# Two-layer transformer trunk: GLA, forgetting attention, memory attention and convolved gated FFN

A Trainium2 kernel in Tile, and a series of changes to it. Each change is traced through the code, then its result is given.

The kernel streams weight panels from DRAM in units of two 128-row chunks and splits each into a high and a low F32R part. It multiplies them on TensorE into PSUM accumulators, and for chosen units `proj_seven` computes a pair of panels with seven block products instead of eight. Work that follows a projection (turning a panel through DRAM, convolution, gating, splitting into `m` or `h`) is queued with `later`, and `passed()`, called as units are loaded, issues each step when its count runs out. The feed-forward block runs its 44 hidden blocks in the three parts of `PARTS`: up panels fill entries of `m`, then the down panels of that part add into `x`. The framework derives semaphores and slot waits from the order in which the code issues accesses, so the count at which a step is issued decides which value its readers see.

## The inputs

The reference program's inputs, by name, type and shape:

~~~text
x: float32 [1, 256, 2048]
mem: float32 [1, 256, 2048]
norm_mix: float32 [2, 2048]
norm_ffn: float32 [2, 2048]
norm_mem: float32 [2048]
norm_final: float32 [2048]
mem_w_kv: float32 [2, 2048, 1024]
gla_w_in: float32 [1, 2048, 5648]
gla_w_gate_up: float32 [1, 16, 1024]
gla_b_gate: float32 [1, 1024]
gla_norm: float32 [1, 1536]
gla_w_out: float32 [1, 2048, 2048]
fox_kv_norm: float32 [2048]
fox_w_kv: float32 [2048, 3084]
fox_b_f: float32 [12]
fox_w_in: float32 [1, 2048, 2048]
fox_w_out: float32 [1, 2048, 2048]
ffn_w_up: float32 [2, 2048, 11264]
ffn_conv_w: float32 [2, 3, 11264]
ffn_conv_b: float32 [2, 11264]
ffn_w_down: float32 [2, 5632, 2048]
~~~

## The kernel

This version passes the check below. Parts that the changes do not touch are left out, as marked.

~~~python
import math
from contextlib import ExitStack
import numpy as np
import concourse.bacc as bacc
import concourse.bass as bass
import concourse.tile as tile
from concourse import mybir
from concourse._compat import with_exitstack
from concourse.bass_utils import run_bass_kernel_spmd
F32 = mybir.dt.float32
F32R = mybir.dt.float32r
I32 = mybir.dt.int32
AF = mybir.ActivationFunctionType
ALU = mybir.AluOpType
PSUM = bass.MemoryType.PSUM
P = 128
T = 256
D = 2048
KC = D // P
HID = 5632
EPS = 1e-6
GLA_H, DK, DV = 4, 256, 384
FOX_H, HD = 12, 128
MEM_H = 4
RANK = 16
TAU = 16.0
BIG = 1e30
PARTS = ((0, 16), (16, 32), (32, 44))
LEVELS = (64, 16, 4)
VERSIONS = ((0, 48), (48, 32), (80, 16))
NVER = 96
NUNIT = 1024
AHEAD = 300
SEVEN = ((3, 5), (3, 5, 7))
LAST = ()
SPREAD = [128 * q + 32 * k + i for k in range(4) for i in range(32) for q in range(4)]
WARM = 8
RING = {"raw": 5, "whi": 4, "wlo": 4}
SCRATCH = 4096
FV_PARTS = ((0, 376), (376, 764), (764, 1152), (1152, 1536))
G_Q, G_K, G_V = 0, 1024, 2048
G_R = G_V + GLA_H * DV
G_OG = G_R + RANK
G_MQ = G_OG + GLA_H * DV
F_K, F_V, F_L = 0, 1536, 3072
def _panels():
    full = list(range(KC))
    out = []
    def tm(key, w, c0, n, kcs=full, more=()):
        out.append((key, w, kcs, [(c0, n), *more], 2))
    def turned(key, w, blocks, kcs=full):
        out.append((key, w, kcs, [(blocks, 512)], 2))
    def four(key, w, c0, kcs=full):
        turned(key, w, [c0 + k * P for k in range(4)], kcs)
# ... lines 55 to 64 left out
    def ffn(l):
        for p, (lo, hi) in enumerate(PARTS):
            for j in range(lo, hi, 2):
                turned(("up", l, j), ("ffn_w_up", l), [c + k * P for c in (0, HID) for k in (j, j + 1)])
            for f in range(4):
                four(("down", l, p, f), ("ffn_w_down", l), f * 512, list(range(lo, hi)))
# ... lines 71 to 73 left out
    for j in range(3):
        four(("fk", j), ("fox_w_kv", None), F_K + j * 512)
    for j, (lo, hi) in enumerate(FV_PARTS):
        more = [] if j else [(F_L, FOX_H)]
        tm(("fv", j), ("fox_w_kv", None), F_V + lo, hi - lo, more=more)
# ... lines 79 to 85 left out
def _layout():
    where, off = {}, 0
    for key, _, kcs, cols, per in _panels():
        n = sum(c[1] for c in cols)
        units = []
        for u in range(0, len(kcs), per):
            units.append((off, kcs[u : u + per], n))
            off += P * per * n
        where[key] = units
    return where, off
_GAINS = ("mix0", "mix1", "ffn0", "ffn1", "mem", "kv")
C_GAIN = {g: i * KC for i, g in enumerate(_GAINS)}
G_N = len(_GAINS) * KC
C_GN = 0
C_BG = C_GN + 12
C_BF = C_BG + 8
C_N = C_BF + 1
M_ID, M_ONE, M_SCAN, M_LVL = 0, 128, 256, 512
M_FOX = M_LVL + NVER * len(LEVELS)
M_N = M_FOX + T
@with_exitstack
def _trunk(ctx: ExitStack, tc: tile.TileContext, xt, xtok, memt, wp, wgu, gns, gfin, cnv, par, msk, out):
    nc = tc.nc
    where, _ = _layout()
    V, S, TE = nc.vector, nc.scalar, nc.tensor
    const = ctx.enter_context(tc.tile_pool(name="const", bufs=1))
    wpool = ctx.enter_context(tc.tile_pool(name="wpool", bufs=4))
    sm = ctx.enter_context(tc.tile_pool(name="small", bufs=2))
    tp = ctx.enter_context(tc.tile_pool(name="turning", bufs=1))
    dp = ctx.enter_context(tc.tile_pool(name="turned", bufs=1, space=bass.MemoryType.DRAM))
    pacc = ctx.enter_context(tc.tile_pool(name="pacc", bufs=4, space=PSUM))
    pwork = ctx.enter_context(tc.tile_pool(name="pwork", bufs=1, space=PSUM))
    gains = const.tile([P, G_N], F32, name="gains")
    part = const.tile([P, C_N], F32, name="part")
    mask = const.tile([P, M_FOX], F32, name="mask")
# ... lines 121 to 123 left out
    def gain(name, i):
        c = C_GAIN[name] + i
        return gains[:, c : c + 1]
    eps = const.tile([P, 1], F32, name="eps")
    nc.gpsimd.memset(eps, EPS)
    x = [const.tile([P, 2, 512], F32, name=f"x{f}") for f in range(4)]
    bufA = [const.tile([P, 2, T], F32R, name=f"A{i}") for i in range(KC)]
    bufB = [const.tile([P, 2, T], F32R, name=f"B{i}") for i in range(KC)]
    with tc.high_priority(offset=2 * AHEAD):
        V.memset(bufB[KC - 1].bitcast(F32), 0.0)
        warm = pwork.tile([P, 512], F32, name="ps_o", tag="o", bufs=1)
        for i in range(WARM):
            TE.matmul(warm, bufB[KC - 1][:, 0, :P], bufB[KC - 1], start=i == 0, stop=i == WARM - 1)
    loads, casts, due = [], [], []
    def later(*steps):
        for units, step in steps:
            due.append([units, step])
    def passed():
        for d in due:
            d[0] -= 1
        for d in [d for d in due if d[0] == 0]:
            due.remove(d)
            with tc.issue_after(casts[-1].ins):
                d[1]()
    def work(tag, bufs=1):
        return pwork.tile([P, 512], F32, name="ps_" + tag, tag=tag, bufs=bufs)
    def load_unit(unit, pieces=1, before=None, pool=wpool):
        off, kcs, n = unit
        w = len(kcs) * n
        raw = wpool.tile([P, NUNIT], F32, name="raw", tag="raw", bufs=RING["raw"])
        hi = pool.tile([P, NUNIT], F32R, name="whi", tag="whi", bufs=RING["whi"] if pool is wpool else 3)
# ... lines 155 to 162 left out
    def split_unit(unit, pieces=1, before=None, pool=wpool):
        with tc.high_priority(offset=AHEAD):
            raw, hi, w = load_unit(unit, pieces, before, pool)
            lo = pool.tile([P, NUNIT], F32R, name="wlo", tag="wlo", bufs=RING["wlo"] if pool is wpool else 3)
            for i in range(pieces):
                s = slice(i * w // pieces, (i + 1) * w // pieces)
                V.tensor_tensor(lo[:, s], raw[:, s], hi[:, s].bitcast(F32), ALU.subtract)
        passed()
        return hi, lo
    def products(accs, src, base, unit, hi, lo, first, last):
        kcs, n = unit[1], unit[2]
        low = []
# ... lines 175 to 183 left out
    def proj_tm(key, src, evac, spare=None, before=None):
        units = where[key]
        n = units[0][2]
        base = min(min(u[1]) for u in units)
        acc = [pacc.tile([P, 512], F32, name="acc", tag="acc") for _ in range(2)]
        ahead = 0 if spare is None else 4
        ready = {}
        for i in range(len(units) + ahead):
            if i < len(units):
                pool = wpool if spare is None or i < 3 else spare
                ready[i] = split_unit(units[i], pool=pool) if before is None else before(i, units[i])
            for bs, u in [((0, 1), i)] if not ahead else [((0,), i), ((1,), i - ahead)]:
                if 0 <= u < len(units):
                    products([(b, acc[b]) for b in bs], src, base, units[u], *ready[u], u == 0, u == len(units) - 1)
                    if u == len(units) - 1:
                        for b in bs:
                            evac(b, acc[b][:, :n])
    def proj_two(keys, src, evacs, late):
        units = [where[k] for k in keys]
        base = min(min(u[1]) for u in units[0])
        acc = [[pacc.tile([P, 512], F32, name="acc", tag="acc") for _ in range(2)] for _ in keys]
        count = len(units[0])
        for part in (range(count - late), range(count - late, count)):
            for i in range(2):
                for u in part:
                    unit = units[i][u]
                    hi, lo = split_unit(unit)
                    products(list(enumerate(acc[i])), src, base, unit, hi, lo, u == 0, u == count - 1)
                if part[-1] == count - 1:
                    for b in range(2):
                        evacs[i](b, acc[i][b][:, : units[i][0][2]])
    def proj_seven(keys, src, forms, evacs, tiles, more, early=False):
# ... lines 216 to 218 left out
        acc = [[pacc.tile([P, 512], F32, name="acc", tag="acc") for _ in range(2)] for _ in keys]
        begun, calls = set(), {}
        shared = []
        def form(a, x, hi, lo, c):
            s = slice(c * n, (c + 1) * n)
            out = []
            for xs, w in ((x[0], hi), (x[1], hi), (x[0], lo)):
                out.append((a, xs, w[:, s]))
            return out
        def emit(groups):
            todo = [g[n] for n in range(2) for g in groups] + [g[2] for g in groups]
            for a, x, w in todo:
                k = id(a)
                calls[k] -= 1
                TE.matmul(a[:, :n], x, w, start=k not in begun, stop=calls[k] == 0)
                begun.add(k)
        def count_calls(a, n):
            calls[id(a)] = calls.get(id(a), 0) + n
        plain = [u for u in range(count) if u not in forms]
        for i in range(2):
            for b in range(2):
                count_calls(acc[i][b], 6 * len(plain))
        for a in (acc[0][0], acc[1][0], acc[0][1]):
            count_calls(a, 3 * len(forms))
        def token(kc, b):
            return [src[kc - base][:, i, b * P : (b + 1) * P] for i in range(2)]
        def halves(raw, single=False):
            w = n if single else 2 * n
            if single:
                hi, lo = (tiles(t, F32R) for t in ("vhi", "vlo"))
            else:
                hi, lo = (wpool.tile([P, NUNIT], F32R, name=t, tag=t, bufs=RING[t]) for t in ("whi", "wlo"))
            hi, lo = hi[:, :w], lo[:, :w]
            casts.append(S.activation(hi, raw, AF.Copy))
            V.tensor_tensor(lo, raw, hi.bitcast(F32), ALU.subtract)
            return hi, lo
        def load(unit):
            off, kcs, n = unit
            w = len(kcs) * n
            raw = wpool.tile([P, NUNIT], F32, name="raw", tag="raw", bufs=RING["raw"])[:, :w]
            loads.append(nc.sync.dma_start(raw, wp[off : off + P * w].rearrange("(p n) -> p n", p=P)))
            return raw
        for u in range(count):
            k0, k1 = units[0][u][1]
            if u not in forms:
                for i in range(2):
                    hi, lo = split_unit(units[i][u])
                    emit([form(acc[i][b], token(kc, b), hi, lo, c) for b in range(2) for c, kc in enumerate((k0, k1))])
                    if u == count - 1:
                        for b in range(2):
                            evacs[i](b, acc[i][b][:, :n])
                if u == count - 2 and count - 1 in forms:
                    evacs[1](1, acc[1][1])
                continue
            if not shared:
                shared += [work(t, m) for t, m in (("t", 1), ("s", 2), ("o", 1), ("s", 2))]
                for a in shared:
                    count_calls(a, 3 * len(forms))
            m1, m5, m6, m7 = shared
            s = forms[u]
            with tc.high_priority(offset=AHEAD + 40):
                r0, r1 = (load(units[i][u]) for i in range(2))
                t13, t24 = (tiles(t, F32)[:, : 2 * n] for t in ("t13", "t24"))
                V.tensor_tensor(t13[:, :n], r1[:, :n], r0[:, :n], ALU.subtract)
                V.tensor_tensor(t13[:, n:], r1[:, n:], r1[:, :n], ALU.subtract)
                V.tensor_tensor(t24[:, :n], r1[:, n:], t13[:, :n], ALU.subtract)
                V.tensor_tensor(t24[:, n:], r0[:, n:], t24[:, :n], ALU.subtract)
            with tc.high_priority(offset=AHEAD):
                v0 = halves(r0)
                v1 = halves(r1[:, n:], True)
            passed()
            emit([form(m1, token(k0, 0), *v0, 0), form(acc[0][0], token(k1, 0), *v0, 1)])
            emit([form(acc[1][0], s(3), *v1, 0)])
            with tc.high_priority(offset=AHEAD):
                v2 = halves(t13)
            emit([form(m5, s(0), *v2, 0), form(m7, s(2), *v2, 1)])
            with tc.high_priority(offset=AHEAD):
                v3 = halves(t24)
            passed()
            emit([form(m6, s(1), *v3, 0), form(acc[0][1], token(k1, 1), *v3, 1)])
            if u == count - 1:
                for i, b in ((0, 0), (1, 0), (0, 1)):
                    evacs[i](b, acc[i][b])
            if early and u == max(forms):
                more(m1, m5, m6, m7)
        if not early:
            more(m1, m5, m6, m7)
    def seven_evacuated(keys, src, forms, evacs, tiles):
        n = where[keys[0]][0][2]
        extra = {}
        def more(m1, m5, m6, m7):
            u, v, w = (tiles(t, F32)[:, :n] for t in ("s16", "s165", "s1675"))
            m1, m5, m6, m7 = (m[:, :n] for m in (m1, m5, m6, m7))
            S.activation(u, m1, AF.Copy)
            V.tensor_tensor(u, u, m6, ALU.add)
            V.tensor_tensor(v, u, m5, ALU.add)
            V.tensor_tensor(u, u, m7, ALU.add)
            V.tensor_tensor(w, u, m5, ALU.add)
            extra.update({(0, 0): m1, (1, 0): v, (0, 1): u, (1, 1): w})
        def evac(i):
            return lambda b, a: evacs[i](b, a, extra[i, b])
        proj_seven(keys, src, forms, [evac(i) for i in range(2)], tiles, more, True)
    def sums_of(src, chunks, f, h, form):
        for c, k in enumerate(chunks):
            V.tensor_tensor(h[:, c, :], *(src[k][:, i, :].bitcast(F32) for i in range(2)), ALU.add)
        (a0, a1), (b0, b1) = ([h[:, c, b * P : (b + 1) * P] for b in range(2)] for c in range(2))
        token_sums(a0, a1, b0, b1, f, form)
    def token_sums(a0, a1, b0, b1, f, form):
        V.tensor_tensor(f[:, 0, :], a1, b1, ALU.add)
        V.tensor_tensor(f[:, 2, :], a0, a1, ALU.subtract)
        V.tensor_tensor(f[:, 1, :], f[:, 0, :], a0, ALU.subtract)
        V.tensor_tensor(f[:, 3, :], b0, f[:, 1, :], ALU.subtract)
        hi, lo = form
        S.activation(hi, f, AF.Copy)
        V.tensor_tensor(lo, f, hi.bitcast(F32), ALU.subtract)
    def turned(pool, bank, width, col, bufs=5):
        t = pool.tile([P, T], F32, name="narrow", tag="tmp", bufs=bufs)
        nc.gpsimd.memset(t, 0.0)
        def take(b, a):
            S.activation(t[:, b * P : b * P + width], a, AF.Copy, scale=col()[:, b : b + 1])
        def turn():
            o = natural(bank[:, :T])
            for b in range(2):
                TE.transpose(o[:, :, b], t[:, b * P : (b + 1) * P], ident)
            return bank[:, :T]
        return take, turn
    def natural(v):
        return v.rearrange("p (t h) -> p t h", h=2)
    def halved(v):
        return v.rearrange("p (h t) -> p t h", h=2)
    class Turn:
        def __init__(self, tag="turned", bufs=4):
            self.square = tp.tile([P, 16, 32, 2], F32, name="square", tag="square", bufs=2)
            self.rows = dp.tile([4, 32, 4, 4, 64], F32, name=tag, tag=tag, bufs=bufs)
        def put(self, b, src):
            V.transpose(self.square[:, :, :, b], src.rearrange("p (c t) -> p c t", t=32))
        def write(self):
            nc.scalar.dma_start(self.rows.rearrange("b i r k t -> (b i) (r k t)"),
                                self.square.rearrange("p c t h -> p (c t h)"))
        def read(self, dst, blocks=range(4), queue=nc.scalar):
            for k in blocks:
                queue.dma_start(dst(k).rearrange("p (b t) -> p b t", b=4),
                                    self.rows[:, :, :, k, :].rearrange("b i r t -> (i r) b t"))
    def back():
        return tp.tile([P, 4, T], F32, name="back", tag="back", bufs=2)
    def transfers(turn, dst, *steps, at=6, second=nc.gpsimd):
        got = []
        def read(blocks):
            if not got:
                got.append(dst())
            t = got[0]
            turn.read(t if callable(t) else lambda k: t[:, k, :], blocks, second if blocks[0] else nc.scalar)
        later((3, turn.write), (at, lambda: read((0, 1))), (at + 1, lambda: read((2, 3))),
              *[(n, lambda step=step: step(got[0])) for n, step in steps])
    def to_features(scales, dst, *steps, at=6, second=nc.gpsimd):
        held = []
        def evac(b, a, extra=None):
            if not held:
                held.append(Turn())
            e = tp.tile([P, 512], F32, name="scaled", tag="scaled", bufs=2)
            for k0, k1, s in scales:
                o, i = e, a
                if k1 - k0 < 4:
                    o, i = (t.rearrange("p (r k i) -> p r k i", r=4, k=4)[:, :, k0:k1, :] for t in (e, a))
                if s is None:
                    S.activation(o, i, AF.Copy)
                else:
                    S.activation(o, i, AF.Copy, scale=s()[:, b : b + 1])
                    if extra is not None:
                        V.scalar_tensor_tensor(o, extra, s()[:, b : b + 1], o, ALU.mult, ALU.add)
            held[0].put(b, e)
            if b:
                transfers(held[0], dst, *steps, at=at, second=second)
        return evac
    def to_values(norm, width, dst, more=None, at=6):
        d = dp.tile([P, 2, width], F32, name="values", tag="values", bufs=4)
        held = []
        def evac(b, a, extra=None):
            e = tp.tile([P, 512], F32, name="scaled", tag="scaled", bufs=2)
            S.activation(e[:, :width], a[:, :width], AF.Copy, scale=norm.col()[:, b : b + 1])
            if extra is not None:
                V.scalar_tensor_tensor(e, extra, norm.col()[:, b : b + 1], e, ALU.mult, ALU.add)
            held.append(e)
            if more is not None:
                more(b, a[:, width:])
            if not b:
                return
            def write():
                for h in range(2):
                    nc.scalar.dma_start(d[:, h, :], held[h][:, :width])
            def read():
                for c in range(2):
                    nc.scalar.dma_start(dst(c), d[64 * c : 64 * (c + 1)].rearrange("p h n -> (p h) n"))
            later((3, write), (at, read))
        return evac
    def split(dst, i, src, g=None, dealt=True):
        hi, lo = dst[i][:, 0, :], dst[i][:, 1, :]
        if dealt:
            hi, lo = (v.rearrange("p (h t) -> p h t", h=2) for v in (hi, lo))
            src = src.rearrange("p (t h) -> p h t", h=2)
        if g is None:
            S.activation(hi, src, AF.Copy)
            V.tensor_tensor(lo, src, hi.bitcast(F32), ALU.subtract)
        else:
            S.activation(hi, src, AF.Copy, scale=g)
            V.scalar_tensor_tensor(lo, src, g, hi.bitcast(F32), ALU.mult, ALU.subtract)
    class Norm:
        def __init__(self, n, tag="x"):
            self.n, self.tag = n, tag
            self.acc = self.y = self.r = None
            self.scaled = {}
        def times(self, factor):
            if factor not in self.scaled:
                t = sm.tile([P, 2], F32, name="times", tag=f"times{len(self.scaled)}")
                V.tensor_scalar(t, self.col(), factor, None, ALU.mult)
                self.scaled[factor] = t
            return self.scaled[factor]
        def add(self, src):
            if self.acc is None:
                self.acc = sm.tile([P, T], F32, name="ssq", tag="ssq", bufs=1)
                S.activation(self.acc, src, AF.Square)
            else:
                sq = sm.tile([P, T], F32, name="sq", tag="sq", bufs=2)
                S.activation(sq, src, AF.Square)
                V.tensor_tensor(self.acc, self.acc, sq, ALU.add)
        def mean(self):
            ps = work("t")
            for b in range(2):
                bs = slice(b * P, (b + 1) * P)
                TE.matmul(ps[:, bs], self.acc[:, bs], ones, start=True, stop=True)
            v = sm.tile([P, 2], F32, name="nv", tag="nv")
            V.tensor_scalar(v, ps[:, 0 : P + 1 : P], 1.0 / self.n, EPS, ALU.mult, ALU.add)
            return v
        def newton(self, y, v, times):
            t = sm.tile(list(y.shape), F32, name="nt", tag="nt" + str(y.shape[1]))
            for _ in range(times):
                V.tensor_tensor(t, y, y, ALU.mult)
                V.tensor_tensor(t, t, v, ALU.mult)
                V.tensor_scalar(t, t, -0.5, 1.5, ALU.mult, ALU.add)
                V.tensor_tensor(y, y, t, ALU.mult)
        def col(self):
            if self.y is None:
                v = self.mean()
                i1 = sm.tile([P, 2], I32, name="ni", tag="ni")
                V.tensor_scalar(i1, v.bitcast(I32), 1, None, ALU.arith_shift_right)
                self.y = sm.tile([P, 2], F32, name="ny", tag="ny" + self.tag)
                V.tensor_scalar(self.y.bitcast(I32), i1, -1.0, float(0x5F3759DF), ALU.mult, ALU.add)
                self.newton(self.y, v, 3)
            return self.y
        def row(self):
            if self.r is None:
                y = self.col()
                dg = sm.tile([P, T], F32, name="dg", tag="sq", bufs=2)
# ... lines 472 to 475 left out
                self.r = sm.tile([P, T], F32, name="row", tag="rowx" if self.tag == "x" else "row",
# ... lines 477 to 479 left out
    class StreamNorm(Norm):
        def __init__(self):
            super().__init__(D)
            self.sums = sm.tile([P, 2, 8], F32, name="sums", tag="sums")
        def add(self, f, b):
            for i in range(2):
                sq = sm.tile([P, T], F32, name="sq", tag="sq", bufs=2)
                S.activation(sq, x[f][:, b, i * T : (i + 1) * T], AF.Square,
                             accum_out=self.sums[:, b, 2 * f + i : 2 * f + i + 1])
        def mean(self):
            s = sm.tile([P, 2], F32, name="nm", tag="nm")
            V.tensor_reduce(s, self.sums, axis=mybir.AxisListType.X, op=ALU.add)
            v = sm.tile([P, 2], F32, name="nv", tag="nv")
            V.tensor_scalar(v, s, 1.0 / D, EPS, ALU.mult, ALU.add)
            return v
    def softmax_tail(p, blk, rsum, pt):
        rc = sm.tile([P, 1], F32, name="rc", tag="rc", bufs=4)
        V.reciprocal(rc, rsum)
        V.tensor_scalar(p, p, rc, None, ALU.mult)
        for j, c in enumerate(pt):
            TE.transpose(c, p[:, j * P : (j + 1) * P], ident)
    def mem_attention(pool, l, q, hd, dst):
        with tc.high_priority(offset=0 if l or not hd else 64):
            mem_head(pool, l, q, hd, dst)
    def mem_head(pool, l, q, hd, dst):
        pt = work("t")
        for b in range(2):
            ps = work("s", 2)
            TE.matmul(ps[:, :T], q[:, b * P : (b + 1) * P], mk[l][:, hd, :], start=True, stop=True)
            mn = sm.tile([P, 1], F32, name="mn", tag="mn", bufs=4)
            V.tensor_reduce(mn, ps[:, :T], axis=mybir.AxisListType.X, op=ALU.min)
            p = pool.tile([P, T], F32, name="p", tag="tmp", bufs=5 - l)
            rs = sm.tile([P, 1], F32, name="rs", tag="rs", bufs=4)
            S.activation(p, ps[:, :T], AF.Exp, bias=mn, scale=-1.0, accum_out=rs)
            softmax_tail(p, b, rs, [pt[:, j * T + b * P : j * T + (b + 1) * P] for j in range(2)])
        pts = pool.tile([P, 512], F32, name="pts", tag="ed", bufs=3 - l)
# ... lines 516 to 525 left out
    mp = [memory[l].enter_context(tc.tile_pool(name=f"memory{l}", bufs=1)) for l in (1, 0)][::-1]
    mk = [mp[l].tile([P, MEM_H, T], F32, name=f"mk{l}") for l in range(2)]
    mv = [mp[l].tile([P, 2, MEM_H * HD], F32, name=f"mv{l}") for l in range(2)]
    with tc.tile_pool(name="load", bufs=1) as lp:
        mraw = [lp.tile([P, KC + 4 * T], F32, name=f"mt{i}") for i in range(4)]
# ... lines 531 to 544 left out
        def first(u, unit):
            return split_unit(unit, 1 if u else 2, lambda piece: None if piece else take_mem(u // 2, u % 2))
        def keys(l):
            def scaled(got):
                for f in range(MEM_H):
                    V.tensor_tensor(natural(mk[0][:, f, :]), natural(mk[0][:, f, :]), halved(nrm.row()), ALU.mult)
            def dst():
                return lambda k: mk[l][:, k, :]
            return to_features([(0, 4, nrm.col if l else None)], dst, *([] if l else [(9, scaled)]))
        def mv_out(l):
            return to_values(nrm, 512, lambda c: mv[l][:, c, :])
# ... lines 556 to 566 left out
        xf = [lp.tile([P, T], F32, name=f"xf{i}") for i in range(KC)]
# ... lines 568 to 583 left out
    def gla(nx, then):
        h, mix = bufB, bufA
        with tc.tile_pool(name="gla", bufs=1) as gp:
            att = [gp.tile([P, 3 * P], F32, name=f"att{i}") for i in range(2)]
            ks = [gp.tile([P, 2, T], F32, name=f"ks{i}") for i in range(2)]
            for t in (*att, *ks):
                nc.gpsimd.memset(t, 0.0)
            glr = gp.tile([P, T], F32, name="glr")
            def values(hd):
                return gp.tile([P, 2, DV], F32, name="gv", tag="gv", bufs=2)
            v0 = values(0)
            take, turn = turned(gp, work("t"), RANK, nx.col)
            def first_values(b, a):
                take(b, a)
                if b:
                    S.activation(glr, turn(), AF.Copy)
            proj_tm(("gv", 0), h, to_values(nx, DV, lambda c: v0[:, c, :], first_values))
            def gates(hd):
                bc = gp.tile([P, 2, T], F32, name="bc", tag="bc")
                wg = gp.tile([P, DK], F32, name="wg", tag="tmp", bufs=5)
                nc.sync.dma_start(wg, wgu[hd])
                for c in range(2):
# ... lines 606 to 609 left out
                    e = gp.tile([P, T], F32, name="ge", tag="tmp", bufs=5)
# ... lines 611 to 613 left out
                    mz = gp.tile([P, T], F32, name="gm", tag="tmp", bufs=5)
# ... lines 615 to 618 left out
            def core(hd, q, k, v, bc):
                at = att[hd % 2]
                e1 = q1 = gp.tile([P, 2, T], F32, name="gq1", tag="ed", bufs=3)
                d1 = k1 = gp.tile([P, 2, T], F32, name="gk1", tag="ed", bufs=3)
                et = sm.tile([P, 2, 2], F32, name="get", tag="get")
# ... lines 624 to 660 left out
                for li, B in enumerate(LEVELS):
                    yield
                    H = B // 4
                    ps = work("s", 2)
                    dd = gp.tile([P, 8, NVER], F32, name="gdd", tag="gdd")
# ... lines 666 to 673 left out
                    if H > 1:
                        kt = ks[li % 2]
                        de = gp.tile([P, 2, T], F32, name="gde", tag="ed", bufs=3)
# ... lines 677 to 703 left out
                for j in range(3):
# ... lines 705 to 708 left out
                    o = gp.tile([P, T], F32, name="onorm", tag="onorm", bufs=3)
# ... lines 710 to 717 left out
            def take_og(j):
                def gated(c):
                    def step(g):
                        for k in (c, c + 1):
                            i = 4 * j + k
                            S.activation(g[:, k, :], g[:, k, :], AF.Silu)
                            o = gp.tile([P, T], F32, name="o", tag="tmp", bufs=5)
                            V.tensor_tensor(natural(o), *(halved(mix[i][:, n, :].bitcast(F32)) for n in range(2)), ALU.add)
                            V.tensor_tensor(g[:, k, :], g[:, k, :], o, ALU.mult)
                            split(mix, i, g[:, k, :])
                    return step
                proj_tm(("og", j), h, to_features([(0, 4, nx.col)], back, (9, gated(0)), (10, gated(2))))
            for hd in range(GLA_H):
# ... lines 731 to 734 left out
                def qk():
                    t = gp.tile([P, 4, T], F32, name="qk", tag="qk", bufs=2)
                    return t
# ... lines 738 to 748 left out
    def fox(nx, kept, then):
        hk, hq = bufB, bufA
        with tc.tile_pool(name="fox", bufs=1) as fp, ExitStack() as ends:
            sums = ends.enter_context(ExitStack())
            kt = fp.tile([P, FOX_H, T], F32, name="fkt")
            mix = bufB[:FOX_H] + [fp.tile([P, 2, T], F32R, name=f"mixed{i}") for i in range(MEM_H)]
            cdram = dp.tile([FOX_H, T], F32, name="cdram")
            cs = fp.tile([P, T], F32, name="fc")
            cc = fp.tile([P, 2, FOX_H], F32, name="fcc")
            sp = sums.enter_context(tc.tile_pool(name="foxsums", bufs=1))
            tiles = [sp.tile([P, 2, 4, P], F32R, name=f"forms{i}") for i in range(2)]
            def form(t):
                return lambda i: [t[:, h, i, :] for h in range(2)]
            def spare_tile(name, dtype):
                return sp.tile([P, NUNIT if name in ("t13", "t24") else 512], dtype, name=name, tag=name)
            def sums_at(src, u, i):
                def step():
                    f, h = (tp.tile([P, 512], F32, name=n, tag="scaled", bufs=2) for n in ("sf", "sh"))
                    sums_of(src, (2 * u, 2 * u + 1), f.rearrange("p (i t) -> p i t", t=P),
                            h.rearrange("p (c t) -> p c t", t=T), [tiles[i][:, n, :, :] for n in range(2)])
                return step
            def keys(j):
                return to_features([(0, 4, nx.col)], lambda: lambda k: kt[:, 4 * j + k, :])
            def queries(f):
                got = []
                def read(blocks):
                    if not got:
                        got.append(back())
                    kept[f].read(lambda k: got[0][:, k, :], blocks)
                def halves(c):
                    for k in (c, c + 1):
                        split(hq, 4 * f + k, got[0][:, k, :], gain("mix1", 4 * f + k))
# ... lines 781 to 783 left out
            def forget():
                fl = turn()
                bias = part[:, C_BF : C_BF + 1]
                e = fp.tile([P, T], F32, name="fe", tag="tmp", bufs=3)
# ... lines 788 to 790 left out
                mz = fp.tile([P, T], F32, name="fm", tag="tmp", bufs=3)
# ... lines 792 to 795 left out
            def columns():
                pc = work("t")
                for b in range(2):
                    TE.transpose(pc[:, b * P : (b + 1) * P], cs[:, b * P : (b + 1) * P], ident)
                V.tensor_copy(cc, pc[:, :T].rearrange("p (b h) -> p b h", b=2)[:, :, :FOX_H])
            def first(b, a):
                take(b, a)
                if b:
                    later((2, forget), (9, columns))
            held = {}
            def values(j, more=None, at=6):
                lo, hi = FV_PARTS[j]
                return to_values(nx, hi - lo, lambda c: held["vt"][:, c, lo:hi], more, at)
# ... lines 809 to 820 left out
            ap = ends.enter_context(tc.tile_pool(name="heads", bufs=1))
            held["vt"] = vt = ap.tile([P, 2, FOX_H * HD], F32, name="fvt")
            foxmask = ap.tile([P, T], F32, name="foxmask")
# ... lines 824 to 826 left out
            def attend(hd, q):
                pb = ap.tile([P, T], F32, name="cb", tag="cb", bufs=2)
                nc.sync.dma_start(pb, cdram[hd : hd + 1, :].to_broadcast([P, T]))
                dm = ap.tile([P, 3 * P], F32, name="dm", tag="dm", bufs=2)
# ... lines 831 to 837 left out
                for b in range(2):
                    n = (b + 1) * P
                    s = slice(b * P, b * P + n)
                    lg = ap.tile([P, T], F32, name="lg", tag="tmp", bufs=4)
                    mn = sm.tile([P, 1], F32, name="mn", tag="mn", bufs=4)
                    V.tensor_tensor_reduce(lg[:, :n], ps[:, s], dm[:, s], 1.0, 3e38, ALU.add, ALU.min, mn)
                    rs = sm.tile([P, 1], F32, name="rs", tag="rs", bufs=4)
                    S.activation(lg[:, :n], lg[:, :n], AF.Exp, bias=mn, scale=-1.0, accum_out=rs)
                    softmax_tail(lg[:, :n], b, rs, [pt[:, j * T + (b - j) * P : j * T + (b - j + 1) * P]
                                                    for j in range(b + 1)])
                pts = ap.tile([P, 512], F32, name="fpt", tag="ed", bufs=2)
                S.activation(pts[:, : 3 * P], pt[:, : 3 * P], AF.Copy)
                po = work("o")
                hs = slice(hd * HD, (hd + 1) * HD)
                TE.matmul(po[:, :T], vt[:, 0, hs], pts[:, :T], start=True, stop=False)
                TE.matmul(po[:, P:T], vt[:, 1, hs], pts[:, T : 3 * P], start=False, stop=True)
                with tc.high_priority(offset=AHEAD):
                    split(mix, hd, po[:, :T])
            for j in range(1, 3):
                proj_tm(("fq", j), hq, to_features(minus, back, *[
                    (9 + c, lambda q, c=c, j=j: attend(4 * j + c, q[:, c, :])) for c in range(4)]))
            add_out(("wo", 1), mix, then, late=2)
    def add_panel(f, then=None):
        def out(b, a):
            V.tensor_tensor(x[f][:, b, :], x[f][:, b, :], a, ALU.add)
            if then is not None:
                then(f, b)
        return out
    def add_out(key, src, then=None, spare=None, late=1):
        proj_two([(*key, f) for f in range(2)], src, [add_panel(f, then) for f in range(2)], late)
        for f in range(2, 4):
            proj_tm((*key, f), src, add_panel(f, then), spare if f == 3 else None)
    def add_seven(key, f, src, forms, tiles, then=None):
        x0, x1 = x[f], x[f + 1]
        def more(m1, m5, m6, m7):
            u, w = (tp.tile([P, 512], F32, name=n, tag="scaled", bufs=2) for n in ("s16", "s167"))
            V.tensor_tensor(x0[:, 0, :], x0[:, 0, :], m1, ALU.add)
            S.activation(u, m1, AF.Copy)
            V.tensor_tensor(u, u, m6, ALU.add)
            V.tensor_tensor(x1[:, 0, :], x1[:, 0, :], u, ALU.add)
            V.tensor_tensor(w, u, m7, ALU.add)
            V.tensor_tensor(x0[:, 1, :], x0[:, 1, :], w, ALU.add)
            V.tensor_tensor(x1[:, 1, :], x1[:, 1, :], w, ALU.add)
            V.tensor_tensor(x1, x1, m5.unsqueeze(1).to_broadcast([P, 2, 512]), ALU.add)
        proj_seven([(*key, g) for g in (f, f + 1)], src, forms, [add_panel(g, then) for g in (f, f + 1)], tiles, more,
                   then is not None)
    def ffn(l, nx, h, m, then, ending=None):
        with tc.tile_pool(name=f"ffn{l}", bufs=1) as fp, ExitStack() as ends:
# ... lines 886 to 888 left out
            sp = sums.enter_context(tc.tile_pool(name=f"sums{l}", bufs=1))
            cw = fp.tile([P, 4 * 88], F32, name="cw")
            nc.sync.dma_start(cw, cnv[l])
            us = [fp.tile([P, 4, T + 2], F32, name=f"u{i}") for i in range(2)]
            for u in us:
                nc.gpsimd.memset(u[:, :, :2], 0.0)
            turn = [0]
            tiles = [sp.tile([P, 2, 4, P], F32R, name=f"forms{i}") for i in range(3)]
            held = []
            def spare_tile(name, dtype):
                return sp.tile([P, 512 if name in ("vhi", "vlo") else NUNIT], dtype, name=name, tag=name)
            def form(t):
                return lambda i: [t[:, h, i, :] for h in range(2)]
            def taken(j, base, u, i):
                cv = []
                for c in range(2):
                    v = u[:, 2 * c + i, :]
                    col = (c * 44 + j + i) * 4
                    w = [cw[:, col + n : col + n + 1] for n in range(4)]
                    r = fp.tile([P, T], F32, name=f"cv{c}", tag=f"cv{c}", bufs=3)
                    S.activation(r, v[:, 2:], AF.Identity, bias=w[3], scale=w[2])
                    V.scalar_tensor_tensor(r, v[:, 1 : T + 1], w[1], r, ALU.mult, ALU.add)
                    V.scalar_tensor_tensor(r, v[:, :T], w[0], r, ALU.mult, ALU.add)
                    cv.append(r)
                S.activation(cv[0], cv[0], AF.Silu)
                V.tensor_tensor(cv[1], cv[0], cv[1], ALU.mult)
                split(m, j + i - base, cv[1])
                if (j - base) // 2 in parts[base]:
                    held.append(cv[1])
                    if i:
                        summed(parts[base][(j - base) // 2])
            def summed(form):
                ab = [natural(h)[:, :, b] for h in held for b in range(2)]
                held.clear()
                token_sums(*ab, sp.tile([P, 4, P], F32, name="sf", tag="sf"), [form[:, h, :, :] for h in range(2)])
            def panel(j, base, slack=0):
                held = []
                def evac(b, a):
                    if not held:
                        held.append(Turn("turned"))
                    e = tp.tile([P, 512], F32, name="scaled", tag="scaled", bufs=2)
                    S.activation(e, a, AF.Copy, scale=nx.col()[:, b : b + 1])
                    held[0].put(b, e)
                    if not b:
                        return
                    u = us[turn[0] % 2]
                    turn[0] += 1
                    later((3, held[0].write), (6, lambda: held[0].read(lambda k: u[:, k, 2:])),
                          (8 + slack, lambda: taken(j, base, u, 0)), (9 + slack, lambda: taken(j, base, u, 1)))
                return evac
            parts = {lo: dict(zip(SEVEN[1] if p < len(PARTS) - 1 else LAST, tiles)) for p, (lo, _) in enumerate(PARTS)}
            for p, (lo, hi) in enumerate(PARTS):
                forms = parts[lo]
                js = list(range(lo, hi, 2))
                if not p:
                    proj_two([("up", l, j) for j in js[:2]], h, [panel(js[0], lo), panel(js[1], lo, 2)], 2)
                    js = js[2:]
                for j in js:
                    proj_tm(("up", l, j), h, panel(j, lo))
                key = ("down", l, p)
                if p < len(PARTS) - 1:
                    for f, at in zip((0, 2), SEVEN):
                        add_seven(key, f, m, {u: form(forms[u]) for u in at}, spare_tile)
                    continue
                if LAST:
                    add_seven(key, 0, m, {u: form(forms[u]) for u in LAST}, spare_tile, then)
                sums.close()
                spare = ending[1](ends) if ending else None
                if not LAST:
                    proj_two([(*key, f) for f in range(2)], m, [add_panel(f, then) for f in range(2)], 1)
                for f in range(2, 4):
                    proj_tm((*key, f), m, add_panel(f, then), spare if f == 3 else None)
    def preparing(name, dst):
        n = StreamNorm()
        turns = {}
        def then(f, b):
            n.add(f, b)
            if not b:
                turns[f] = Turn("xturned", 4)
            turns[f].put(b, x[f][:, b, :])
            if not b:
                return
            def halves(c):
                def step(t):
                    for k in (c, c + 1):
                        split(dst, 4 * f + k, t[:, k, :], gain(name, 4 * f + k))
                return step
            transfers(turns[f], back, (9, halves(0)), (10, halves(2)))
        return n, then, turns
    n, then, _ = preparing("ffn0", bufB)
    gla(nx, then)
    memory[0].close()
    n2, then, turns = preparing("kv", bufB)
# ... lines 982 to 987 left out
    def opened(ends):
        op = ends.enter_context(tc.tile_pool(name="gain", bufs=1))
        gf = op.tile([P, D], F32, name="gf")
        nc.sync.dma_start(gf, gfin.to_broadcast([P, D]))
        junk = op.tile([P, 1], F32, name="junk")
        def then(f, b):
            fin.add(f, b)
            if f == 0 and b == 0:
                S.activation(junk, fin.sums[:, 0, 0:1], AF.Sqrt)
            y = made.get("y")
# ... lines 998 to 1001 left out
            s = sm.tile([P, 1], F32, name="fs", tag="fs")
            V.tensor_reduce(s, fin.sums[:, b, :], axis=mybir.AxisListType.X, op=ALU.add)
            r = sm.tile([P, 1], F32, name="root", tag="root")
            S.activation(r, s, AF.Sqrt, bias=eps, scale=1.0 / D)
            v = sm.tile([P, 1], F32, name="fv", tag="fv")
            V.tensor_scalar(v, s, 1.0 / D, EPS, ALU.mult, ALU.add)
            V.reciprocal(r, r)
            fin.newton(r, v, 1)
            for g in range(4):
                t = y[:, b, :] if g == 3 else x[g][:, b, :]
                if g == 1:
                    S.activation(t, t, AF.Copy, scale=r)
                else:
                    V.tensor_scalar(t, t, r, None, ALU.mult)
                (nc.scalar if g == 1 else nc.sync).dma_start(out[b, :, g * 512 : (g + 1) * 512], t)
        return then
    def closing(ends):
        op = ends.enter_context(tc.tile_pool(name="store", bufs=1))
        made["y"] = op.tile([P, 2, 512], F32, name="y")
        return op
# ... lines 1022 to 1035 left out
def _chunked(v):
    return np.asarray(v, np.float32).reshape(-1, P).T
def _spread(v):
    t = np.empty((v.shape[0], 4, 512), np.float32)
    t[:, :, SPREAD] = np.asarray(v, np.float32).reshape(-1, 4, 512)
    return t.reshape(v.shape[0], D)
def _dealt(v):
    return v.reshape(P, 2, -1).transpose(1, 0, 2).reshape(T, -1)
def kernel(**inputs):
# ... lines 1045 to 1088 left out
    aps = [nc.dram_tensor(n, v.shape, mybir.dt.from_np(v.dtype), kind="ExternalInput").ap()
           for n, v in arrays.items()]
    aps.append(nc.dram_tensor("out", (2, P, D), F32, kind="ExternalOutput").ap())
# ... lines 1092 to 1098 left out
~~~

## The check

Each version is built for the chip and then run in the instruction-level simulator with its race detector on. The run must end, and the outputs must be finite and agree with the reference within bounds. A version can fail by a data race (a PSUM bank conflict among them), a semaphore race, a deadlock, NaN or inf, wrong values, a read of memory that it has not written, or a refusal by the build. The simulator fills memory that was never written with NaN and refuses most reads of bytes that still belong to an earlier tile. Tile gives a tile its slot at its first write; tiles of one tag take their slots in the order in which the code first writes them, while other ready work may be reordered; a deadlock over slots is found when the kernel is built.

## Change 1, to the kernel above

This one passes the check and is taken as given; a later change starts from it.

~~~diff
--- before.py
+++ after.py
@@ -923,7 +923,7 @@
                 token_sums(*ab, sp.tile([P, 4, P], F32, name="sf", tag="sf"), [form[:, h, :, :] for h in range(2)])
             def panel(j, base, slack=0):
                 held = []
-                def evac(b, a):
+                def evac(b, a, extra=None):
                     if not held:
                         held.append(Turn("turned"))
                     e = tp.tile([P, 512], F32, name="scaled", tag="scaled", bufs=2)
~~~

## Change 2, on top of change 1

~~~diff
--- before.py
+++ after.py
@@ -33,6 +33,7 @@
 AHEAD = 300
 SEVEN = ((3, 5), (3, 5, 7))
 LAST = ()
+UP = (4,)
 SPREAD = [128 * q + 32 * k + i for k in range(4) for i in range(32) for q in range(4)]
 WARM = 8
 RING = {"raw": 5, "whi": 4, "wlo": 4}
@@ -896,27 +897,52 @@
             tiles = [sp.tile([P, 2, 4, P], F32R, name=f"forms{i}") for i in range(3)]
             held = []
             def spare_tile(name, dtype):
-                return sp.tile([P, 512 if name in ("vhi", "vlo") else NUNIT], dtype, name=name, tag=name)
+                return sp.tile([P, NUNIT if name in ("t13", "t24") else 512], dtype, name=name, tag=name)
             def form(t):
-                return lambda i: [t[:, h, i, :] for h in range(2)]
-            def taken(j, base, u, i):
-                cv = []
-                for c in range(2):
-                    v = u[:, 2 * c + i, :]
+                return lambda i: [t[:, k, i, :] for k in range(2)]
+            mixed = [sp.tile([P, 2, 4, P], F32R, name=f"mixed{i}") for i in range(len(UP))]
+            def mixed_at(u, t):
+                def step():
+                    f, g = (tp.tile([P, 512], F32, name=n, tag="scaled", bufs=2) for n in ("sf", "sh"))
+                    sums_of(h, (2 * u, 2 * u + 1), f.rearrange("p (i t) -> p i t", t=P),
+                            g.rearrange("p (c t) -> p c t", t=T), [t[:, k, :, :] for k in range(2)])
+                return step
+            later(*[(18 + 2 * i, mixed_at(u, t)) for i, (u, t) in enumerate(zip(UP, mixed))])
+            def taps(t, u, j, n, c):
+                for i in range(2):
+                    k = 2 * c + i
                     col = (c * 44 + j + i) * 4
-                    w = [cw[:, col + n : col + n + 1] for n in range(4)]
-                    r = fp.tile([P, T], F32, name=f"cv{c}", tag=f"cv{c}", bufs=3)
-                    S.activation(r, v[:, 2:], AF.Identity, bias=w[3], scale=w[2])
-                    V.scalar_tensor_tensor(r, v[:, 1 : T + 1], w[1], r, ALU.mult, ALU.add)
-                    V.scalar_tensor_tensor(r, v[:, :T], w[0], r, ALU.mult, ALU.add)
-                    cv.append(r)
-                S.activation(cv[0], cv[0], AF.Silu)
-                V.tensor_tensor(cv[1], cv[0], cv[1], ALU.mult)
-                split(m, j + i - base, cv[1])
-                if (j - base) // 2 in parts[base]:
-                    held.append(cv[1])
-                    if i:
-                        summed(parts[base][(j - base) // 2])
+                    g = [cw[:, col + q : col + q + 1] for q in range(4)]
+                    if n == 2:
+                        S.activation(t[:, k, :], u[:, k, 2:], AF.Identity, bias=g[3], scale=g[2])
+                    else:
+                        S.activation(t[:, k, :], u[:, k, n : T + n], AF.Copy, scale=g[n])
+            def convolved(j, base, u, at, last):
+                got = []
+                def middle(c):
+                    if not got:
+                        got.extend((back(), back()))
+                    taps(got[0], u, j, 2, c)
+                def side(n, c):
+                    taps(got[1], u, j, n, c)
+                    if c:
+                        V.tensor_tensor(got[0], got[0], got[1], ALU.add)
+                def gated():
+                    a = got[0]
+                    S.activation(a[:, :2, :], a[:, :2, :], AF.Silu)
+                    V.tensor_tensor(a[:, 2:, :], a[:, :2, :], a[:, 2:, :], ALU.mult)
+                def parted():
+                    a = got[0]
+                    for i in range(2):
+                        split(m, j + i - base, a[:, 2 + i, :])
+                    c = (j - base) // 2
+                    if c in parts[base]:
+                        held.extend(a[:, 2 + i, :] for i in range(2))
+                        summed(parts[base][c])
+                steps = [lambda c=c: middle(c) for c in range(2)]
+                steps += [lambda n=n, c=c: side(n, c) for n in (1, 0) for c in range(2)]
+                steps += [gated, parted]
+                later(*[(at + (i // 2 if last else i), step) for i, step in enumerate(steps)])
             def summed(form):
                 ab = [natural(h)[:, :, b] for h in held for b in range(2)]
                 held.clear()
@@ -928,13 +954,15 @@
                         held.append(Turn("turned"))
                     e = tp.tile([P, 512], F32, name="scaled", tag="scaled", bufs=2)
                     S.activation(e, a, AF.Copy, scale=nx.col()[:, b : b + 1])
+                    if extra is not None:
+                        V.scalar_tensor_tensor(e, extra, nx.col()[:, b : b + 1], e, ALU.mult, ALU.add)
                     held[0].put(b, e)
                     if not b:
                         return
                     u = us[turn[0] % 2]
                     turn[0] += 1
-                    later((3, held[0].write), (6, lambda: held[0].read(lambda k: u[:, k, 2:])),
-                          (8 + slack, lambda: taken(j, base, u, 0)), (9 + slack, lambda: taken(j, base, u, 1)))
+                    later((3, held[0].write), (6, lambda: held[0].read(lambda k: u[:, k, 2:])))
+                    convolved(j, base, u, 8 + slack, j + 2 in (p[1] for p in PARTS))
                 return evac
             parts = {lo: dict(zip(SEVEN[1] if p < len(PARTS) - 1 else LAST, tiles)) for p, (lo, _) in enumerate(PARTS)}
             for p, (lo, hi) in enumerate(PARTS):
@@ -942,6 +970,10 @@
                 js = list(range(lo, hi, 2))
                 if not p:
                     proj_two([("up", l, j) for j in js[:2]], h, [panel(js[0], lo), panel(js[1], lo, 2)], 2)
+                    js = js[2:]
+                while len(js) > 2:
+                    seven_evacuated([("up", l, j) for j in js[:2]], h, {u: form(t) for u, t in zip(UP, mixed)},
+                                    [panel(js[0], lo), panel(js[1], lo, 2)], spare_tile)
                     js = js[2:]
                 for j in js:
                     proj_tm(("up", l, j), h, panel(j, lo))
~~~

The change computes most up-projection panels in pairs with `seven_evacuated`, adds `extra` in `evac`, and spreads the convolution over eight deferred steps on `back` tiles. Two things are to be checked: whether each panel's `parted` writes its chunks of `m` before the down projection's products on them are issued, and whether two `back` slots serve the overlapping `convolved` sequences without a circular wait.

`split_unit` calls `passed()` once, before that unit's `products`. In the part `(32, 44)` the loop pairs 32 with 34 and 36 with 38, so `proj_tm` projects 40 and then 42. Let T be the count at panel 40's second `evac`. Since 42 ends no part, its eight steps fall at T+8 to T+15, with `parted` last. Panel 42 takes T+1 to T+8. The down `proj_two` has six units and `late` 1, so its first key takes units 0 to 4 at T+9 to T+13.

Unit 4 holds chunks 40 and 41, entries 8 and 9 of `m`. Its products for `f` = 0 are issued at T+13, two counts before `parted` splits those entries. Dependencies follow code order, so these matmuls read what panel 24 left there, and `x[0]` receives finite but wrong sums.

The `back` slots close no circle. Panel 38 first writes at T+2 while panel 36 holds both slots until steps at T+4 and T+6, but those steps need nothing that panel 38 writes.

Verdict: it gives wrong values.

Result: the version gave wrong values.

~~~text
output 0 (1, 256, 2048): relative error 1.727e-01 (under 2e-2 is asked for); farthest at (0, 172, 259): -1.053892731666565 for 2.3475472927093506
~~~

## Change 3, to the kernel above

~~~diff
--- before.py
+++ after.py
@@ -33,6 +33,7 @@
 AHEAD = 300
 SEVEN = ((3, 5), (3, 5, 7))
 LAST = ()
+UP = (3, 5)
 SPREAD = [128 * q + 32 * k + i for k in range(4) for i in range(32) for q in range(4)]
 WARM = 8
 RING = {"raw": 5, "whi": 4, "wlo": 4}
@@ -896,27 +897,66 @@
             tiles = [sp.tile([P, 2, 4, P], F32R, name=f"forms{i}") for i in range(3)]
             held = []
             def spare_tile(name, dtype):
-                return sp.tile([P, 512 if name in ("vhi", "vlo") else NUNIT], dtype, name=name, tag=name)
+                return sp.tile([P, NUNIT if name in ("t13", "t24") else 512], dtype, name=name, tag=name)
             def form(t):
-                return lambda i: [t[:, h, i, :] for h in range(2)]
-            def taken(j, base, u, i):
-                cv = []
-                for c in range(2):
-                    v = u[:, 2 * c + i, :]
+                return lambda i: [t[:, k, i, :] for k in range(2)]
+            mixed = [sp.tile([P, 2, 4, P], F32R, name=f"mixed{i}") for i in range(len(UP))]
+            def mixed_at(u, t):
+                def step():
+                    f, g = (tp.tile([P, 512], F32, name=n, tag="scaled", bufs=2) for n in ("sf", "sh"))
+                    sums_of(h, (2 * u, 2 * u + 1), f.rearrange("p (i t) -> p i t", t=P),
+                            g.rearrange("p (c t) -> p c t", t=T), [t[:, k, :, :] for k in range(2)])
+                return step
+            later(*[(18 + 2 * i, mixed_at(u, t)) for i, (u, t) in enumerate(zip(UP, mixed))])
+            def taps(t, u, j, n, c):
+                for i in range(2):
+                    k = 2 * c + i
                     col = (c * 44 + j + i) * 4
-                    w = [cw[:, col + n : col + n + 1] for n in range(4)]
-                    r = fp.tile([P, T], F32, name=f"cv{c}", tag=f"cv{c}", bufs=3)
-                    S.activation(r, v[:, 2:], AF.Identity, bias=w[3], scale=w[2])
-                    V.scalar_tensor_tensor(r, v[:, 1 : T + 1], w[1], r, ALU.mult, ALU.add)
-                    V.scalar_tensor_tensor(r, v[:, :T], w[0], r, ALU.mult, ALU.add)
-                    cv.append(r)
-                S.activation(cv[0], cv[0], AF.Silu)
-                V.tensor_tensor(cv[1], cv[0], cv[1], ALU.mult)
-                split(m, j + i - base, cv[1])
-                if (j - base) // 2 in parts[base]:
-                    held.append(cv[1])
-                    if i:
-                        summed(parts[base][(j - base) // 2])
+                    g = [cw[:, col + q : col + q + 1] for q in range(4)]
+                    if n == 2:
+                        S.activation(t[:, k, :], u[:, k, 2:], AF.Identity, bias=g[3], scale=g[2])
+                    else:
+                        S.activation(t[:, k, :], u[:, k, n : T + n], AF.Copy, scale=g[n])
+            def convolved(j, base, u, at, last):
+                got = []
+                def tiles_of(n):
+                    if not got:
+                        got.extend(back() for _ in range(n))
+                    return got
+                def middle():
+                    for c in range(2):
+                        taps(tiles_of(2)[0], u, j, 2, c)
+                def side(n):
+                    for c in range(2):
+                        taps(got[1], u, j, n, c)
+                    V.tensor_tensor(got[0], got[0], got[1], ALU.add)
+                def parted(i):
+                    split(m, j + i - base, got[0][:, 2 + i, :])
+                    c = (j - base) // 2
+                    if i and c in parts[base]:
+                        held.extend(got[0][:, 2 + n, :] for n in range(2))
+                        summed(parts[base][c])
+                def gated():
+                    a = got[0]
+                    S.activation(a[:, :2, :], a[:, :2, :], AF.Silu)
+                    V.tensor_tensor(a[:, 2:, :], a[:, :2, :], a[:, 2:, :], ALU.mult)
+                    for i in range(2):
+                        parted(i)
+                def block(i):
+                    a = tiles_of(1)[0]
+                    for c in range(2):
+                        k, col = 2 * c + i, (c * 44 + j + i) * 4
+                        g = [cw[:, col + q : col + q + 1] for q in range(4)]
+                        r = a[:, k, :]
+                        S.activation(r, u[:, k, 2:], AF.Identity, bias=g[3], scale=g[2])
+                        for n in (1, 0):
+                            V.scalar_tensor_tensor(r, u[:, k, n : T + n], g[n], r, ALU.mult, ALU.add)
+                    S.activation(a[:, i, :], a[:, i, :], AF.Silu)
+                    V.tensor_tensor(a[:, 2 + i, :], a[:, i, :], a[:, 2 + i, :], ALU.mult)
+                    parted(i)
+                steps = [lambda i=i: block(i) for i in range(2)] if last else [
+                    middle, lambda: side(1), lambda: side(0), gated]
+                later(*[(at + i, step) for i, step in enumerate(steps)])
             def summed(form):
                 ab = [natural(h)[:, :, b] for h in held for b in range(2)]
                 held.clear()
@@ -933,8 +973,8 @@
                         return
                     u = us[turn[0] % 2]
                     turn[0] += 1
-                    later((3, held[0].write), (6, lambda: held[0].read(lambda k: u[:, k, 2:])),
-                          (8 + slack, lambda: taken(j, base, u, 0)), (9 + slack, lambda: taken(j, base, u, 1)))
+                    later((3, held[0].write), (6, lambda: held[0].read(lambda k: u[:, k, 2:])))
+                    convolved(j, base, u, 8 + slack, j + 2 in (p[1] for p in PARTS))
                 return evac
             parts = {lo: dict(zip(SEVEN[1] if p < len(PARTS) - 1 else LAST, tiles)) for p, (lo, _) in enumerate(PARTS)}
             for p, (lo, hi) in enumerate(PARTS):
~~~

The change replaces `taken` with `convolved`, which runs the convolution and gating in deferred steps on `back` tiles, and prepares `mixed` sums of `h`. Two things are to be checked: whether every chunk of `m` is split before the down projection's products on it are issued, and whether the two `back` slots are always released in time for the next first write.

An up panel in `proj_tm` takes eight counts of `passed()`. Its steps come 8 to 11 counts after its `evac`, with both `parted` calls inside `gated`; a part's last panel uses `block` at 8 and 9. In the first part panel 12 is evacuated at 56 and split at 67, and panel 14 is evacuated at 64 and split at 72 and 73. The down units start at 65, two counts each, so unit 6 comes at 77 and unit 7 at 79.

The third part is tighter. With panel 40 evacuated at T, its split is at T+11 and the first key's unit 4 at T+13. Panel 42 is split at T+16 and T+17, and unit 5 comes at T+19. Every split precedes its products.

The `back` windows are 22–25 for panel 0, 26–29 for panel 2, 32–35 for panel 4, and then every eight counts to the part's end; the up panels of later parts keep that spacing. Each panel's last read, in `gated` or `block`, is issued before the next panel's first write, so a slot waits only for earlier instructions.

Verdict: it passes the check.

Result: the version passed the check.

## Change 4, on top of change 3

~~~diff
--- before.py
+++ after.py
@@ -33,7 +33,7 @@
 AHEAD = 300
 SEVEN = ((3, 5), (3, 5, 7))
 LAST = ()
-UP = (3, 5)
+UP = (4,)
 SPREAD = [128 * q + 32 * k + i for k in range(4) for i in range(32) for q in range(4)]
 WARM = 8
 RING = {"raw": 5, "whi": 4, "wlo": 4}
@@ -308,7 +308,8 @@
         n = where[keys[0]][0][2]
         extra = {}
         def more(m1, m5, m6, m7):
-            u, v, w = (tiles(t, F32)[:, :n] for t in ("s16", "s165", "s1675"))
+            p, q = (tiles(t, F32) for t in ("t13", "t24"))
+            u, v, w = p[:, :n], p[:, n : 2 * n], q[:, :n]
             m1, m5, m6, m7 = (m[:, :n] for m in (m1, m5, m6, m7))
             S.activation(u, m1, AF.Copy)
             V.tensor_tensor(u, u, m6, ALU.add)
@@ -963,7 +964,7 @@
                 token_sums(*ab, sp.tile([P, 4, P], F32, name="sf", tag="sf"), [form[:, h, :, :] for h in range(2)])
             def panel(j, base, slack=0):
                 held = []
-                def evac(b, a):
+                def evac(b, a, extra=None):
                     if not held:
                         held.append(Turn("turned"))
                     e = tp.tile([P, 512], F32, name="scaled", tag="scaled", bufs=2)
@@ -982,6 +983,10 @@
                 js = list(range(lo, hi, 2))
                 if not p:
                     proj_two([("up", l, j) for j in js[:2]], h, [panel(js[0], lo), panel(js[1], lo, 2)], 2)
+                    js = js[2:]
+                while len(js) > 2:
+                    seven_evacuated([("up", l, j) for j in js[:2]], h, {u: form(t) for u, t in zip(UP, mixed)},
+                                    [panel(js[0], lo), panel(js[1], lo, 2)], spare_tile)
                     js = js[2:]
                 for j in js:
                     proj_tm(("up", l, j), h, panel(j, lo))
~~~

The change sets `UP` to one unit, sends pairs of up-projection panels through `seven_evacuated` with an `evac` that accepts `extra`, and keeps the sums of `more` in `t13` and `t24`. Two things are to be checked: whether the `t13` and `t24` slots are free when `more` first writes them, and whether both terms, `a` and `extra`, reach the `e` that `put` transposes.

`sp` has one buffer per tag. Unit 4 is the only form unit, and `halves(t13)` and `halves(t24)` make the last reads of its tiles before `if early and u == max(forms)` calls `more`. The new tiles `p` and `q` therefore wait only for instructions already issued, and the slots come free. Both are `NUNIT` = 1024 wide, so `u` and `v` fit side by side at `n` = 512.

`acc[1][1]` receives six matmuls for each of the seven plain units and none for unit 4, whose chunks are 8 and 9 of `h`. `more` puts the missing sum in `extra[1, 1]`, and likewise the missing terms of the other three accumulators. The call `evacs[i](b, a, extra[i, b])` delivers them to `evac`, which now accepts the argument. Its body copies only `a` into `e`, scaled by `nx.col()`, and passes `e` to `put`.

No line adds `extra`. Every paired panel is turned, convolved and gated without those products, so `m` and then `x` hold finite but wrong numbers.

Verdict: it gives wrong values.

Result: the version gave wrong values.

~~~text
output 0 (1, 256, 2048): relative error 4.285e-01 (under 2e-2 is asked for); farthest at (0, 159, 902): 0.45334750413894653 for -5.281464576721191
~~~

## Change 5, to the kernel above

~~~diff
--- before.py
+++ after.py
@@ -307,7 +307,8 @@
         n = where[keys[0]][0][2]
         extra = {}
         def more(m1, m5, m6, m7):
-            u, v, w = (tiles(t, F32)[:, :n] for t in ("s16", "s165", "s1675"))
+            p, q = (tiles(t, F32) for t in ("t13", "t24"))
+            u, v, w = p[:, :n], p[:, n : 2 * n], q[:, :n]
             m1, m5, m6, m7 = (m[:, :n] for m in (m1, m5, m6, m7))
             S.activation(u, m1, AF.Copy)
             V.tensor_tensor(u, u, m6, ALU.add)
~~~

The change makes `more` in `seven_evacuated` place `u`, `v` and `w` in new tiles of tags `t13` and `t24` instead of three tiles of their own. Two things are to be checked: whether the earlier `t13` and `t24` tiles have had their last read in code order when `more` writes, and whether the new tiles hold all `2 * n` columns undisturbed until `evacs` read them.

`proj_seven` takes one `t13` and one `t24` tile per form unit. `t24` is built from `t13`, then `halves(t13)` and `halves(t24)` read them, and the products use only the `hi` and `lo` copies. `seven_evacuated` passes `True` for `early`, so `more` runs at the end of unit `max(forms)`, after all those reads in the code. With one buffer per tag, the first writes of `p` and `q` wait for accessors that were issued earlier and that need nothing from `more`.

Both `spare_tile` functions give these tags `NUNIT` = 1024 columns, and `proj_seven` itself already slices `2 * n` of them. `u` is `p[:, :n]`, `v` is `p[:, n : 2 * n]` and `w` is `q[:, :n]`, so the three are disjoint. `v` reads `u` before `m7` is added to it, and `w` reads it after.

The units past `max(forms)` are plain and take only the `raw`, `whi` and `wlo` rings. The next writer of either tag is a form unit of a later `proj_seven`, and its slot waits until the `evacs` have read `extra`.

Verdict: it passes the check.

Result: the version passed the check.

## Change 6, on top of change 3

~~~diff
--- before.py
+++ after.py
@@ -33,7 +33,7 @@
 AHEAD = 300
 SEVEN = ((3, 5), (3, 5, 7))
 LAST = ()
-UP = (3, 5)
+UP = (4,)
 SPREAD = [128 * q + 32 * k + i for k in range(4) for i in range(32) for q in range(4)]
 WARM = 8
 RING = {"raw": 5, "whi": 4, "wlo": 4}
@@ -919,55 +919,43 @@
                         S.activation(t[:, k, :], u[:, k, n : T + n], AF.Copy, scale=g[n])
             def convolved(j, base, u, at, last):
                 got = []
-                def tiles_of(n):
+                def middle(c):
                     if not got:
-                        got.extend(back() for _ in range(n))
-                    return got
-                def middle():
-                    for c in range(2):
-                        taps(tiles_of(2)[0], u, j, 2, c)
-                def side(n):
-                    for c in range(2):
-                        taps(got[1], u, j, n, c)
-                    V.tensor_tensor(got[0], got[0], got[1], ALU.add)
-                def parted(i):
-                    split(m, j + i - base, got[0][:, 2 + i, :])
-                    c = (j - base) // 2
-                    if i and c in parts[base]:
-                        held.extend(got[0][:, 2 + n, :] for n in range(2))
-                        summed(parts[base][c])
+                        got.extend((back(), back()))
+                    taps(got[0], u, j, 2, c)
+                def side(n, c):
+                    taps(got[1], u, j, n, c)
+                    if c:
+                        V.tensor_tensor(got[0], got[0], got[1], ALU.add)
                 def gated():
                     a = got[0]
                     S.activation(a[:, :2, :], a[:, :2, :], AF.Silu)
                     V.tensor_tensor(a[:, 2:, :], a[:, :2, :], a[:, 2:, :], ALU.mult)
+                def parted():
+                    a = got[0]
                     for i in range(2):
-                        parted(i)
-                def block(i):
-                    a = tiles_of(1)[0]
-                    for c in range(2):
-                        k, col = 2 * c + i, (c * 44 + j + i) * 4
-                        g = [cw[:, col + q : col + q + 1] for q in range(4)]
-                        r = a[:, k, :]
-                        S.activation(r, u[:, k, 2:], AF.Identity, bias=g[3], scale=g[2])
-                        for n in (1, 0):
-                            V.scalar_tensor_tensor(r, u[:, k, n : T + n], g[n], r, ALU.mult, ALU.add)
-                    S.activation(a[:, i, :], a[:, i, :], AF.Silu)
-                    V.tensor_tensor(a[:, 2 + i, :], a[:, i, :], a[:, 2 + i, :], ALU.mult)
-                    parted(i)
-                steps = [lambda i=i: block(i) for i in range(2)] if last else [
-                    middle, lambda: side(1), lambda: side(0), gated]
-                later(*[(at + i, step) for i, step in enumerate(steps)])
+                        split(m, j + i - base, a[:, 2 + i, :])
+                    c = (j - base) // 2
+                    if c in parts[base]:
+                        held.extend(a[:, 2 + i, :] for i in range(2))
+                        summed(parts[base][c])
+                steps = [lambda c=c: middle(c) for c in range(2)]
+                steps += [lambda n=n, c=c: side(n, c) for n in (1, 0) for c in range(2)]
+                steps += [gated, parted]
+                later(*[(at + (i // 2 if last else i), step) for i, step in enumerate(steps)])
             def summed(form):
                 ab = [natural(h)[:, :, b] for h in held for b in range(2)]
                 held.clear()
                 token_sums(*ab, sp.tile([P, 4, P], F32, name="sf", tag="sf"), [form[:, h, :, :] for h in range(2)])
             def panel(j, base, slack=0):
                 held = []
-                def evac(b, a):
+                def evac(b, a, extra=None):
                     if not held:
                         held.append(Turn("turned"))
                     e = tp.tile([P, 512], F32, name="scaled", tag="scaled", bufs=2)
                     S.activation(e, a, AF.Copy, scale=nx.col()[:, b : b + 1])
+                    if extra is not None:
+                        V.scalar_tensor_tensor(e, extra, nx.col()[:, b : b + 1], e, ALU.mult, ALU.add)
                     held[0].put(b, e)
                     if not b:
                         return
~~~

The change sets `UP` to one unit, recasts `convolved` as eight smaller deferred steps, two per count for a part's last panel, and lets `evac` add `extra`. Two things are to be checked: whether the `back` tiles of successive panels get their two slots without a circular wait, and whether `parted` fills each chunk of `m` before the down projection's products on it are issued.

Panel 0 is evacuated at count 14 and uses its `back` tiles from 22 to 29; panel 2, with slack 2, uses its own from 26 to 33. Panel 2's first write at 26 needs the slot of panel 0's `got[1]`, last used at 27, and its second tile, at 28, needs that of `got[0]`, last read by `parted` at 29. Panel 0's steps touch only their own tiles, `u`, `cw` and `m`, so they wait for nothing of panel 2. Panel 4 first writes its two tiles at 32 and 34, after panel 2's last uses at 31 and 33, and later windows do not overlap. There is no circle.

In the part `(32, 44)` let T be the count at panel 40's second `evac`. It is not the part's last panel, so `parted` is step 8, at T+15. Panel 42's projection takes T+1 to T+8, and the down `proj_two` issues units 0 to 4 of `f` = 0 at T+9 to T+13.

Unit 4 multiplies chunks 40 and 41, entries 8 and 9 of `m`, at T+13. They still hold panel 24's blocks, so `x[0]` accumulates wrong products.

Verdict: it gives wrong values.

Result: the version gave wrong values.

~~~text
output 0 (1, 256, 2048): relative error 1.727e-01 (under 2e-2 is asked for); farthest at (0, 172, 259): -1.053892970085144 for 2.34755539894104
~~~
